# Mixture-of-experts stage: last pipelined turn shortened, so that no token gather, transpose or weight split runs for a block past the end

A Trainium2 kernel in raw Bass, reviewed for correctness before it was run.

## The reference

~~~python
import math
import jax, jax.numpy as jnp
from jax import lax
import numpy as np
D_MODEL = 1024
BATCH = 1
SEQ = 2048
DEPTH = 1
CHUNK = 64
NORM_EPS = 1e-6
POOL_WIDTH = D_MODEL // 4
POOL_WINDOWS = (2, 4, 8, 16)
POOL_GROUPS = len(POOL_WINDOWS)
POOL_GROUP_DIM = POOL_WIDTH // POOL_GROUPS
ATTN_HEAD_DIM = 64
ATTN_HEADS = D_MODEL // 256
ATTN_V_DIM = 2 * ATTN_HEAD_DIM
ATTN_QK_WIDTH = ATTN_HEADS * 2 * ATTN_HEAD_DIM
ATTN_V_WIDTH = ATTN_HEADS * ATTN_V_DIM
ROPE_THETA = 10000.0
Q_BLOCK = 128
SSM_WIDTH = D_MODEL // 4
SSM_GROUP_DIM = 16
SSM_GROUPS = SSM_WIDTH // SSM_GROUP_DIM
SSM_STATE = 64
DT_MIN = 0.001
DT_MAX = 0.1
IN_WIDTH = POOL_WIDTH + 2 * ATTN_QK_WIDTH + ATTN_V_WIDTH + SSM_WIDTH
N_BRANCHES = 3
MOE_GROUPS = 4
EXPERTS_PER_GROUP = 8
N_EXPERTS = MOE_GROUPS * EXPERTS_PER_GROUP
TOP_K_EXPERT = 2
EXPERT_FF = 512
MOE_BLOCK = 128
kernel_name = "hybrid_chunk_causal_pool_diffattn_s5_hmoe"
def rmsnorm(x, g):
    xf = x.astype(jnp.float32)
    y = xf * lax.rsqrt(jnp.mean(xf * xf, axis=-1, keepdims=True) + NORM_EPS)
    return (y * g.astype(jnp.float32)).astype(x.dtype)
def modulate(h, shift, scale):
    return h * (1.0 + scale[:, None, :]) + shift[:, None, :]
def rope_tables(positions):
    inv = ROPE_THETA ** (-jnp.arange(0, ATTN_HEAD_DIM, 2, dtype=jnp.float32) / ATTN_HEAD_DIM)
    ang = positions.astype(jnp.float32)[..., None] * inv
    return jnp.cos(ang)[:, :, None, None, :], jnp.sin(ang)[:, :, None, None, :]
def apply_rope(t, cos, sin):
    t1, t2 = jnp.split(t, 2, axis=-1)
    return jnp.concatenate([t1 * cos - t2 * sin, t2 * cos + t1 * sin], axis=-1)
def pool_mixer(u, pool_w, pool_scale):
    B, S, _ = u.shape
    ug = u.astype(jnp.float32).reshape(B, S, POOL_GROUPS, POOL_GROUP_DIM)
    cs = jnp.cumsum(ug, axis=1)
    t = jnp.arange(1, S + 1, dtype=jnp.float32)
    outs = []
    for g, w in enumerate(POOL_WINDOWS):
        cg = cs[:, :, g]
        prev = jnp.pad(cg, ((0, 0), (w, 0), (0, 0)))[:, :S]
        cnt = jnp.minimum(t, float(w))[None, :, None]
        outs.append((cg - prev) / cnt - ug[:, :, g])
    pooled = jnp.stack(outs, axis=2)
    y = jnp.einsum('bsgc,gcd->bsgd', pooled, pool_w.astype(jnp.float32)).reshape(B, S, POOL_WIDTH)
    return (y * pool_scale.astype(jnp.float32)).astype(u.dtype)
def diff_attention(q, k, v, cos, sin, q_g, k_g, lq1, lk1, lq2, lk2, subln_g, lambda_init):
    B, S, _ = q.shape
    H, dh, E = ATTN_HEADS, ATTN_HEAD_DIM, ATTN_V_DIM
    qf = rmsnorm(q.astype(jnp.float32).reshape(B, S, H, 2, dh), q_g)
    kf = rmsnorm(k.astype(jnp.float32).reshape(B, S, H, 2, dh), k_g)
    vf = v.astype(jnp.float32).reshape(B, S, H, E)
    qf = apply_rope(qf, cos, sin) * (dh ** -0.5)
    kf = apply_rope(kf, cos, sin)
    lam = (jnp.exp(jnp.sum(lq1.astype(jnp.float32) * lk1.astype(jnp.float32)))
           - jnp.exp(jnp.sum(lq2.astype(jnp.float32) * lk2.astype(jnp.float32))) + lambda_init)
    nb = S // Q_BLOCK
    qb = jnp.moveaxis(qf.reshape(B, nb, Q_BLOCK, H, 2, dh), 1, 0)
    k_chunk = jnp.arange(S) // CHUNK
    def block(args):
        qi, i = args
        s = jnp.einsum('bqhmd,bkhmd->bhmqk', qi, kf)
        q_chunk = (i * Q_BLOCK + jnp.arange(Q_BLOCK)) // CHUNK
        mask = k_chunk[None, :] <= q_chunk[:, None]
        p = jax.nn.softmax(jnp.where(mask, s, -1e30), axis=-1)
        a = p[:, :, 0] - lam * p[:, :, 1]
        return jnp.einsum('bhqk,bkhe->bqhe', a, vf)
    o = lax.map(block, (qb, jnp.arange(nb)))
    o = jnp.moveaxis(o, 0, 1).reshape(B, S, H, E)
    o = rmsnorm(o, subln_g) * (1.0 - lambda_init)
    return o.reshape(B, S, H * E).astype(q.dtype)
def ssm_mixer(u, lam_re, lam_im, log_dt, b_re, b_im, c_re, c_im, d_skip, glu_w, glu_b):
    B, S, _ = u.shape
    f32 = jnp.float32
    uf = u.astype(f32)
    ug = uf.reshape(B, S, SSM_GROUPS, SSM_GROUP_DIM)
    lr, li = lam_re.astype(f32), lam_im.astype(f32)
    dt = jnp.exp(log_dt.astype(f32))[:, None]
    mag = jnp.exp(lr * dt)
    ar, ai = mag * jnp.cos(li * dt), mag * jnp.sin(li * dt)
    nr, ni = ar - 1.0, ai
    den = lr * lr + li * li
    kr, ki = (nr * lr + ni * li) / den, (ni * lr - nr * li) / den
    br, bi = b_re.astype(f32), b_im.astype(f32)
    bbr = kr[..., None] * br - ki[..., None] * bi
    bbi = kr[..., None] * bi + ki[..., None] * br
    bur = jnp.einsum('bsgc,gpc->bsgp', ug, bbr)
    bui = jnp.einsum('bsgc,gpc->bsgp', ug, bbi)
    a_r = jnp.broadcast_to(ar, bur.shape)
    a_i = jnp.broadcast_to(ai, bui.shape)
    def combine(e1, e2):
        a1r, a1i, b1r, b1i = e1
        a2r, a2i, b2r, b2i = e2
        return (a2r * a1r - a2i * a1i, a2r * a1i + a2i * a1r,
                a2r * b1r - a2i * b1i + b2r, a2r * b1i + a2i * b1r + b2i)
    _, _, xr, xi = lax.associative_scan(combine, (a_r, a_i, bur, bui), axis=1)
    y = (jnp.einsum('bsgp,gcp->bsgc', xr, c_re.astype(f32))
         - jnp.einsum('bsgp,gcp->bsgc', xi, c_im.astype(f32))).reshape(B, S, SSM_WIDTH)
    y = jax.nn.gelu(y + d_skip.astype(f32) * uf)
    y = y * jax.nn.sigmoid(y @ glu_w.astype(f32) + glu_b.astype(f32))
    return y.astype(u.dtype)
def moe_dispatch(ht, e_idx, e_w, w1, w3, w2):
    T, D = ht.shape
    n_slots = T * TOP_K_EXPERT
    e_flat = e_idx.reshape(-1)
    w_flat = e_w.reshape(-1)
    tok_flat = jnp.repeat(jnp.arange(T, dtype=jnp.int32), TOP_K_EXPERT)
    order = jnp.argsort(e_flat)
    e_s, tok_s, w_s = e_flat[order], tok_flat[order], w_flat[order]
    counts = jnp.zeros((N_EXPERTS,), jnp.int32).at[e_flat].add(1)
    padded = (counts + MOE_BLOCK - 1) // MOE_BLOCK * MOE_BLOCK
    start = jnp.cumsum(counts) - counts
    pend = jnp.cumsum(padded)
    pstart = pend - padded
    dest = pstart[e_s] + (jnp.arange(n_slots, dtype=jnp.int32) - start[e_s])
    L = n_slots + N_EXPERTS * MOE_BLOCK
    nblk = L // MOE_BLOCK
    buf_tok = jnp.zeros((L,), jnp.int32).at[dest].set(tok_s)
    buf_w = jnp.zeros((L,), w_s.dtype).at[dest].set(w_s)
    blk_start = jnp.arange(nblk, dtype=jnp.int32) * MOE_BLOCK
    blk_e = jnp.minimum(jnp.sum(pend[None, :] <= blk_start[:, None], axis=1), N_EXPERTS - 1)
    xb = ht[buf_tok].reshape(nblk, MOE_BLOCK, D)
    def run_block(args):
        xblk, e = args
        return (jax.nn.silu(xblk @ w1[e]) * (xblk @ w3[e])) @ w2[e]
    yb = lax.map(run_block, (xb, blk_e)).reshape(L, D)
    return jnp.zeros((T, D), yb.dtype).at[buf_tok].add(yb * buf_w[:, None].astype(yb.dtype))
def hier_moe(h, rg_w, rg_b, re_w, re_b, w1, w3, w2):
    B, S, D = h.shape
    ht = h.reshape(B * S, D)
    T = B * S
    pg = jax.nn.softmax((ht @ rg_w).astype(jnp.float32) + rg_b.astype(jnp.float32), axis=-1)
    pg_top, g_idx = lax.top_k(pg, 1)
    el = ((ht @ re_w).astype(jnp.float32) + re_b.astype(jnp.float32)).reshape(T, MOE_GROUPS, EXPERTS_PER_GROUP)
    el_sel = jnp.take_along_axis(el, g_idx[:, :, None], axis=1)[:, 0]
    pe = jax.nn.softmax(el_sel, axis=-1)
    pe_top, e_local = lax.top_k(pe, TOP_K_EXPERT)
    w = pg_top * pe_top / jnp.sum(pe_top, axis=-1, keepdims=True)
    e_idx = g_idx * EXPERTS_PER_GROUP + e_local
    return moe_dispatch(ht, e_idx, w, w1, w3, w2).reshape(B, S, D)
def setup_inputs(seed: int = 0) -> dict:
    key = jax.random.key(seed)
    ks = jax.random.split(key, 40)
    f32 = jnp.float32
    L, D = DEPTH, D_MODEL
    def nrm(k, shape, scale):
        return jax.random.normal(k, shape, f32) * scale
    x = nrm(ks[0], (BATCH, SEQ, D), 1.0)
    c = nrm(ks[1], (BATCH, D), 1.0)
    start = jax.random.randint(ks[2], (BATCH, 1), 0, 16384, dtype=jnp.int32)
    positions = start + jnp.arange(SEQ, dtype=jnp.int32)[None, :]
    n = jnp.arange(SSM_STATE, dtype=f32)
    return {
        "x": x,
        "c": c,
        "positions": positions,
        "ada_w": nrm(ks[3], (L, D, 6 * D), 0.5 * D ** -0.5),
        "ada_b": nrm(ks[4], (L, 6 * D), 0.01),
        "norm1_g": 1.0 + nrm(ks[5], (L, D), 0.02),
        "w_in": nrm(ks[6], (L, D, IN_WIDTH), D ** -0.5),
        "pool_w": nrm(ks[7], (L, POOL_GROUPS, POOL_GROUP_DIM, POOL_GROUP_DIM), POOL_GROUP_DIM ** -0.5),
        "pool_scale": 1.0 + nrm(ks[8], (L, POOL_WIDTH), 0.02),
        "q_norm_g": 1.0 + nrm(ks[9], (L, ATTN_HEAD_DIM), 0.02),
        "k_norm_g": 1.0 + nrm(ks[10], (L, ATTN_HEAD_DIM), 0.02),
        "lambda_q1": nrm(ks[11], (L, ATTN_HEAD_DIM), 0.1),
        "lambda_k1": nrm(ks[12], (L, ATTN_HEAD_DIM), 0.1),
        "lambda_q2": nrm(ks[13], (L, ATTN_HEAD_DIM), 0.1),
        "lambda_k2": nrm(ks[14], (L, ATTN_HEAD_DIM), 0.1),
        "subln_g": 1.0 + nrm(ks[15], (L, ATTN_V_DIM), 0.02),
        "lam_re": -0.5 + nrm(ks[16], (L, SSM_GROUPS, SSM_STATE), 0.01),
        "lam_im": math.pi * n + nrm(ks[17], (L, SSM_GROUPS, SSM_STATE), 0.01),
        "log_dt": jax.random.uniform(ks[18], (L, SSM_GROUPS), f32, math.log(DT_MIN), math.log(DT_MAX)),
        "b_re": nrm(ks[19], (L, SSM_GROUPS, SSM_STATE, SSM_GROUP_DIM), (2 * SSM_GROUP_DIM) ** -0.5),
        "b_im": nrm(ks[20], (L, SSM_GROUPS, SSM_STATE, SSM_GROUP_DIM), (2 * SSM_GROUP_DIM) ** -0.5),
        "c_re": nrm(ks[21], (L, SSM_GROUPS, SSM_GROUP_DIM, SSM_STATE), (2 * SSM_STATE) ** -0.5),
        "c_im": nrm(ks[22], (L, SSM_GROUPS, SSM_GROUP_DIM, SSM_STATE), (2 * SSM_STATE) ** -0.5),
        "d_skip": nrm(ks[23], (L, SSM_WIDTH), 1.0),
        "glu_w": nrm(ks[24], (L, SSM_WIDTH, SSM_WIDTH), SSM_WIDTH ** -0.5),
        "glu_b": nrm(ks[25], (L, SSM_WIDTH), 0.01),
        "proj_a": nrm(ks[26], (L, POOL_WIDTH, D), POOL_WIDTH ** -0.5),
        "proj_b": nrm(ks[27], (L, ATTN_V_WIDTH, D), ATTN_V_WIDTH ** -0.5),
        "proj_c": nrm(ks[28], (L, SSM_WIDTH, D), SSM_WIDTH ** -0.5),
        "gate_w": nrm(ks[29], (L, D, N_BRANCHES * D), D ** -0.5),
        "gate_b": nrm(ks[30], (L, N_BRANCHES * D), 0.01),
        "w_out": nrm(ks[31], (L, D, D), D ** -0.5),
        "norm2_g": 1.0 + nrm(ks[32], (L, D), 0.02),
        "router_g_w": nrm(ks[33], (L, D, MOE_GROUPS), D ** -0.5),
        "router_g_b": nrm(ks[34], (L, MOE_GROUPS), 0.01),
        "router_e_w": nrm(ks[35], (L, D, N_EXPERTS), D ** -0.5),
        "router_e_b": nrm(ks[36], (L, N_EXPERTS), 0.01),
        "moe_w1": nrm(ks[37], (L, N_EXPERTS, D, EXPERT_FF), D ** -0.5),
        "moe_w3": nrm(ks[38], (L, N_EXPERTS, D, EXPERT_FF), D ** -0.5),
        "moe_w2": nrm(ks[39], (L, N_EXPERTS, EXPERT_FF, D), EXPERT_FF ** -0.5),
    }
def reference(x, c, positions, ada_w, ada_b, norm1_g, w_in, pool_w, pool_scale,
              q_norm_g, k_norm_g, lambda_q1, lambda_k1, lambda_q2, lambda_k2, subln_g,
              lam_re, lam_im, log_dt, b_re, b_im, c_re, c_im, d_skip, glu_w, glu_b,
              proj_a, proj_b, proj_c, gate_w, gate_b, w_out, norm2_g,
              router_g_w, router_g_b, router_e_w, router_e_b, moe_w1, moe_w3, moe_w2):
    cos, sin = rope_tables(positions)
    c_act = jax.nn.silu(c)
    splits = [POOL_WIDTH, POOL_WIDTH + ATTN_QK_WIDTH, POOL_WIDTH + 2 * ATTN_QK_WIDTH,
              POOL_WIDTH + 2 * ATTN_QK_WIDTH + ATTN_V_WIDTH]
    for l in range(DEPTH):
        lambda_init = 0.8 - 0.6 * math.exp(-0.3 * l)
        mod = c_act @ ada_w[l] + ada_b[l]
        sh1, sc1, g1, sh2, sc2, g2 = jnp.split(mod, 6, axis=-1)
        h = modulate(rmsnorm(x, norm1_g[l]), sh1, sc1)
        z = h @ w_in[l]
        u_a, q, k, v, u_c = jnp.split(z, splits, axis=-1)
        ya = pool_mixer(u_a, pool_w[l], pool_scale[l])
        yb = diff_attention(q, k, v, cos, sin, q_norm_g[l], k_norm_g[l], lambda_q1[l], lambda_k1[l],
                            lambda_q2[l], lambda_k2[l], subln_g[l], lambda_init)
        yc = ssm_mixer(u_c, lam_re[l], lam_im[l], log_dt[l], b_re[l], b_im[l], c_re[l], c_im[l],
                       d_skip[l], glu_w[l], glu_b[l])
        ga, gb, gc = jnp.split(jax.nn.sigmoid(h @ gate_w[l] + gate_b[l]), N_BRANCHES, axis=-1)
        mixed = ga * (ya @ proj_a[l]) + gb * (yb @ proj_b[l]) + gc * (yc @ proj_c[l])
        x = x + g1[:, None, :] * (mixed @ w_out[l])
        h2 = modulate(rmsnorm(x, norm2_g[l]), sh2, sc2)
        x = x + g2[:, None, :] * hier_moe(h2, router_g_w[l], router_g_b[l], router_e_w[l], router_e_b[l],
                                          moe_w1[l], moe_w3[l], moe_w2[l])
    return x
_drawn_inputs = setup_inputs
def setup_inputs(seed=0):
    import zlib
    import numpy as np
    out = dict(_drawn_inputs(seed))
    spreads = {}
    factors = {'ada_b': 4.331,
     'norm1_g': 8.0,
     'pool_scale': 8.0,
     'q_norm_g': 8.0,
     'k_norm_g': 8.0,
     'lambda_q1': 4.368,
     'lambda_k1': 8.0,
     'lambda_q2': 8.0,
     'lambda_k2': 8.0,
     'subln_g': 55.953,
     'lam_re': 64.0,
     'lam_im': 55.96,
     'log_dt': 64.0,
     'b_re': 64.0,
     'b_im': 64.0,
     'c_re': 64.0,
     'c_im': 64.0,
     'glu_b': 200.0,
     'gate_b': 22.645,
     'norm2_g': 4.737,
     'router_g_b': 22.708,
     'router_e_b': 26.451}
    for name, (base, spread) in spreads.items():
        noise = np.random.default_rng([zlib.crc32(name.encode()), seed]).standard_normal(out[name].shape)
        drawn = base * np.exp(spread * noise) if base else spread * noise
        out[name] = __import__('jax').numpy.asarray(drawn.astype(out[name].dtype))
    for name, factor in factors.items():
        out[name] = (out[name] * factor).astype(out[name].dtype)
    return out
~~~

## The kernel before

This version passed the check below.

Parts that the change does not touch are left out, as marked.

~~~python
import math
from contextlib import ExitStack
import numpy as np
import concourse.bass as bass
from concourse import mybir
F32 = mybir.dt.float32
F32R = mybir.dt.float32r
I32 = mybir.dt.int32
U32 = mybir.dt.uint32
ALU = mybir.AluOpType
ACT = mybir.ActivationFunctionType
AX = mybir.AxisListType.X
P = 128
T = 2048
D = 1024
KD = D // P
NT = T // P
TB = T // 512
EPS = 1e-6
HEADS = 4
DH = 64
POOL_W = 256
QK_W = 512
SSM_W = 256
# ... lines 25 to 28 left out
IN_W = C0 + SSM_W
LAMBDA_INIT = 0.8 - 0.6 * math.exp(-0.3 * 0)
NEG = -1e30
GROUPS = 16
SL = 8
SC = T // SL
NE = 32
FF = 512
NB_OUT = 66
CONSTS = {}
# ... lines 39 to 44 left out
CONST_W = _at
# ... lines 46 to 77 left out
KEPT = []
class Stage:
# ... lines 80 to 85 left out
    def sb(self, name, shape, dt=F32):
        return self.ctx.enter_context(self.nc.sbuf_tensor(f"{self.name}_{name}", shape, dt))
    def ps(self, name, shape):
        return self.ctx.enter_context(self.nc.psum_tensor(f"{self.name}_{name}", shape, F32))
    def sem(self, name):
        s = self.ctx.enter_context(self.nc.semaphore(f"{self.name}_{name}"))
        self.sems.append(s)
        return s
    def kept_sem(self, name):
        s = self.nc.semaphore(f"{self.name}_{name}")
# ... lines 96 to 137 left out
def stage_attention(nc, g, h_hi, h_lo, late_hi, late_lo, wt):
    RING = 3
    CH, NU = 6, 12
# ... lines 141 to 150 left out
    NP = len(pairs)
    def turns_before(item):
        return item // NT * NP + first_pair[item % NT]
    with Stage(nc, "att") as s:
# ... lines 155 to 158 left out
        S = s.sb("S", [P, RING, 2, T])
# ... lines 160 to 531 left out
class GateFill:
    def __init__(self, nc, g, sems, tiles, h_hi, h_lo, c0, count, ring, last=False, crossed=False):
        self.nc, self.g, self.tiles, self.h_hi, self.h_lo = nc, g, tiles, h_hi, h_lo
        self.c0, self.count, self.ring, self.last = c0, count, ring, last
        self.bank = [sems.ps("gate_bank0", [P, 512]), sems.ps("gate_bank1", [P, 512])]
        self.raw_ready, self.w_high, self.w_split = sems.sem("raw_ready"), sems.sem("w_high"), sems.sem("w_split")
        self.summed, self.placed = sems.sem("gate_summed"), sems.sem("gate_placed")
        self.stored = [sems.sem("gate_stored0"), sems.sem("gate_stored1")]
        self.loads = count - 2 if last else count
        self.crossed = crossed
    def unit(self, u):
# ... lines 543 to 548 left out
    def load_next(self, sp, j):
        if self.last and j + 2 >= self.count:
            return
        sp.wait_ge(self.w_split, j + 1)
# ... lines 553 to 561 left out
    def wait_all(self, sp):
        sp.wait_ge(self.raw_ready, 16 * self.loads)
        for b in range(2):
            sp.wait_ge(self.stored[b], 16 * self.count)
    def higher(self, act, j):
        if self.last and j + 1 >= self.count:
            return
        if j >= 1:
# ... lines 570 to 580 left out
    def out(self, act, u):
# ... lines 582 to 584 left out
        self.nc.scalar.activation(self.tiles["out"][:, u % 2, :], self.bank[u % 2][:], ACT.Identity,
                                  bias=self.tiles["gb"][:, self.c0 + self.unit(u)[0]:self.c0 + self.unit(u)[0] + 1]).then_inc(self.placed, 1)
        if u % 2 == 1 and u // 2 + 1 < self.count:
            self.higher(act, u // 2 + 1)
    def group(self, pe, n):
# ... lines 590 to 602 left out
def stage_pool(nc, g, uc, tiles, h_hi, h_lo):
    with Stage(nc, "pooling") as s:
# ... lines 605 to 607 left out
        A, B = s.sb("A", [P, T]), s.sb("B", [P, T])
# ... lines 609 to 717 left out
def stage_ssm(nc, g, uc, ycT, tiles, h_hi, h_lo):
    GU = 4
    LEVELS = (SC - 1).bit_length()
    with Stage(nc, "ssm") as s:
        UY = s.sb("UY", [P, 2, GROUPS, SL * 16])
# ... lines 723 to 737 left out
        E = s.sb("E", [P, GU, 2 * SL, 16])
# ... lines 739 to 742 left out
        TT = s.sb("TT", [P, GU, P])
        X = s.sb("X", [P, GU, SC + 1])
        RJ, R, ucp, U = (ycT[:].rearrange("p a n -> p (a n)")[:, i * 1024:(i + 1) * 1024] for i in range(4))
        RJ = RJ.rearrange("p (a b n) -> p a b n", a=2, b=GU)
        R = R.rearrange("p (a b n) -> p a b n", a=2, b=GU)
        ucp = ucp.rearrange("p (a b n) -> p a b n", a=2, b=GU)
        U = U.rearrange("p (b n) -> p b n", b=GU)
# ... lines 750 to 759 left out
        TURNS = GROUPS // GU
        G2 = 2 * math.sqrt(2 / math.pi)
        units = [(hc, f, i0) for hc in range(2) for f in range(2) for i0 in (0, 4)]
        fill = GateFill(nc, g, s, tiles, h_hi, h_lo, 3, 21, 0, last=True)
        with nc.Block() as block:
            @block.sync
# ... lines 766 to 1150 left out
def stage_project(nc, g, rooms, h_hi, h_lo, wt):
    NZ, NF = 7, 8
# ... lines 1153 to 1155 left out
    NC = len(chunks)
    units = [(c, tb) for tb in range(TB) for c in range(2)] + [(c, tb) for c in range(2, NC) for tb in range(TB)]
    is_z = [chunks[c][0] == "z" for c, _ in units]
    order = [is_z[:n].count(is_z[n]) for n in range(len(units))]
    NU, NT8 = len(units), TB * KD
    x_t = g["x"][0].rearrange("(t p) n -> p t n", p=P)
# ... lines 1162 to 1164 left out
    ROW_AT = (16, 20, 24, 27)
    XR, AR, W = 8, 7, 2 * D
# ... lines 1167 to 1174 left out
    with Stage(nc, "project") as s:
# ... lines 1176 to 1198 left out
        early_ready = [s.sem(f"early_ready{i}") for i in range(AR)]
        x_ready = [s.sem(f"x_ready{i}") for i in range(XR)]
        z_stored = [s.sem("z_stored0"), s.sem("z_stored1")]
        qk_stored = [s.sem("qk_stored0"), s.sem("qk_stored1")]
# ... lines 1203 to 1205 left out
        with nc.Block() as block:
            @block.sync
            def _(sp):
                def load_early(k):
                    sp.dma_start(early[k % AR], g["ada_w"][0][k * P:(k + 1) * P, 0:W]).then_inc(early_ready[k % AR], 16)
                def load_x(i):
                    sp.dma_start(x[:, i % XR, :], x_t[:, i, :]).then_inc(x_ready[i % XR], 16)
                def load_w(c):
                    src = w_in[:, :, chunks[c][1] * P:(chunks[c][1] + 1) * P] if c < NC else gate_w[:, :, (c - NC) * P:(c - NC + 1) * P]
# ... lines 1215 to 1273 left out
                for n in range(4, NU + 2):
# ... lines 1275 to 1293 left out
                    if n == 30:
                        sp.dma_start(g["late_hi"], h_hi[1][:].bitcast(F32)).then_inc(q["kept"], 16)
                        sp.dma_start(g["late_lo"], h_lo[1][:].bitcast(F32)).then_inc(q["kept"], 16)
                    if n >= 2 and not is_z[n - 2]:
                        store_qk(n - 2)
                    if n < NU and is_z[n]:
# ... lines 1300 to 1308 left out
            def _(pool):
                nc.gpsimd.memset(eps[:], EPS).then_inc(q["biased"], 1)
                nc.gpsimd.memset(half_pi[:], math.pi / 2).then_inc(q["biased"], 1)
                for i in range(NT):
                    if not on_dve(i):
                        pool.wait_ge(f["reduced"], i + 1)
                        nc.gpsimd.tensor_scalar(x[:, i % XR, :], x[:, i % XR, :], ss[:, i:i + 1], None, ALU.mult).then_inc(f["scaled_pool"], 1)
# ... lines 1316 to 1322 left out
                for n in range(NU):
                    if not is_z[n]:
                        low(n)
            @block.tensor
            def _(pe):
# ... lines 1328 to 1338 left out
                def mean(n):
# ... lines 1340 to 1343 left out
                    pe.matmul(bank[4 + m % 2][:], const(g, "half"), sq2[:, m % 2, :], start=True, stop=True).then_inc(q["meaned"], 1)
                def turn(n):
                    tb, k = n // KD, n % KD
                    if k == 0:
# ... lines 1348 to 1375 left out
                for n in range(KD):
                    turn(n)
                pe.wait_ge(f["col_ready"], 1)
                for n in range(KD, NT8):
                    turn(n)
                    tb, k = n // KD - 1, n % KD
                    products(2 * tb + k // 4, k % 4 * 2, k % 4 * 2 + 2)
                for n in range(2 * TB - 2, NU + 2):
                    if n in ROW_AT:
                        row(ROW_AT.index(n))
                    if n < NU:
                        products(n, 0, KD)
                    if 1 <= n <= NU and not is_z[n - 1]:
                        mean(n - 1)
            @block.scalar
            def _(act):
# ... lines 1392 to 1394 left out
                def square_x(i):
                    act.wait_ge(x_ready[i % XR], 16 * (i // XR + 1))
                    if i >= 1:
                        act.wait_ge(f["squared"], i)
# ... lines 1399 to 1464 left out
                for n in range(2 * TB - 2, NU + 2):
                    if n >= 2 and not is_z[n - 2]:
                        high(n - 2)
                    if n == 11:
# ... lines 1469 to 1476 left out
                    if n < NU and is_z[n]:
                        place_z(n)
                    if n < NU and not is_z[n]:
                        square(n)
                    if 1 <= n <= NU and not is_z[n - 1]:
                        root(n - 1)
                    if n < NU and not is_z[n]:
                        swap(n)
            @block.vector
            def _(dve):
# ... lines 1487 to 1582 left out
                for n in range(2 * TB - 2, NU + 2):
# ... lines 1584 to 1598 left out
                    for m in range(pieces_by(n - 1), pieces_by(n)):
                        sum_ada(m)
                    if 1 <= n <= NU and not is_z[n - 1]:
                        norm(n - 1)
                    if n < NU and not is_z[n]:
                        rope(n)
        s.end()
def stage_merge_out(nc, g, lg, r):
    NU = KD * TB
    PIECES = 2 * KD
    RAW = 8
# ... lines 1610 to 1615 left out
    with Stage(nc, "out") as s:
# ... lines 1617 to 1658 left out
        RX = 3
# ... lines 1660 to 1664 left out
        q.update({n: s.sem(n) for n in names.split()})
        x_ready = [s.sem(f"x_ready{i}") for i in range(RX)]
        x1_stored = [s.sem(f"x1_stored{i}") for i in range(RX)]
        h2_stored = [s.sem("h2_stored0"), s.sem("h2_stored1")]
        with ExitStack() as first:
            sg = first.enter_context(nc.sbuf_tensor("out_sg", [P, 3, 3, 512], F32))
            mx = first.enter_context(nc.sbuf_tensor("out_mx", [P, 2, 512], F32))
            mx_hi = first.enter_context(nc.sbuf_tensor("out_mx_hi", [P, 2, 512], F32R))
            mx_lo = first.enter_context(nc.sbuf_tensor("out_mx_lo", [P, 2, 512], F32R))
# ... lines 1674 to 1683 left out
        with nc.Block() as block:
            @block.sync
            def _(sp):
# ... lines 1687 to 1694 left out
                def load_x(i):
                    sp.dma_start(x[:, i % RX, :], x_t[:, i, :]).then_inc(x_ready[i % RX], 16)
                for n in range(RAW):
                    load_piece(sp, n)
# ... lines 1699 to 1761 left out
            def _(pe):
# ... lines 1763 to 1781 left out
                def product(i, nh):
# ... lines 1783 to 1797 left out
                    mm.then_inc(q["summed"], 1)
                def turn(i):
                    pe.wait_ge(q["shifted"], i + 1)
                    for half in range(2):
# ... lines 1802 to 1825 left out
                for i in range(NT + 2):
                    if i < NT:
                        turn(i)
                    if i + 2 < NT:
                        product(i + 2, 0)
# ... lines 1831 to 1893 left out
            def _(dve):
# ... lines 1895 to 1930 left out
                def add(i):
                    dve.wait_ge(x_ready[i % RX], 16 * (i // RX + 1))
                    for nh in range(2):
                        dve.wait_ge(q["summed"], 2 * i + nh + 1)
# ... lines 1935 to 1946 left out
                tt, ts = nc.vector.tensor_tensor, nc.vector.tensor_scalar
                part = lambda at, n, last: r["routes"][:, at:at + n].rearrange("p (t e) -> p t e", e=last)
                all_cand, all_em, all_top = part(2080, 16, 4), part(2112, 128, NE), part(2240, 32, 8)
                all_at, ef, all_best = part(2272, 32, 8).bitcast(U32), part(2304, 8, 4), r["routes"][:, 2312:2316]
# ... lines 1951 to 2008 left out
def stage_moe(nc, g, r, lg):
    w1, w3 = (g[n][0].rearrange("e (k p) n -> e p k n", p=P) for n in ("moe_w1", "moe_w3"))
    w2 = g["moe_w2"][0].rearrange("e (k p) n -> e p k n", p=P)
    KF = FF // P
    W13, SLOT, SLOTS = KD * FF, 2 * KD * FF, 3
    W2_AT, SLOTS2 = SLOTS * SLOT, 2
    NBK, LAST = NB_OUT, 4
    R, PW, P13, P2, KS = 5, 1024, 8, 2, 2
    PP = P13 + P2
    h2 = g["h2"]
    with Stage(nc, "moe") as s:
# ... lines 2020 to 2022 left out
        W = s.sb("W", [P, W2_AT + SLOTS2 * W13])
# ... lines 2024 to 2038 left out
        def scratch(*shape, dt=F32):
            n = math.prod(shape)
            v = W[:, room[0]:room[0] + n]
            room[0] += n
            if dt is not F32:
                v = v.bitcast(dt)
            return v.rearrange("p (a b) -> p a b", b=shape[-1]) if len(shape) == 2 else v
# ... lines 2046 to 2056 left out
        yb = [s.ps(f"yb{i}", [P, 512]) for i in range(2)]
        names = ("w13_high w2_high w1_low w3_low w2_low used block_done idx_copied x_turned x_high x_split "
                 "gated silued hidden h_turned h_high h_split y_placed go gathering finished "
                 "dve_done ranked owned owners hot slots_made blk_made row_ready row_copied y_free out_stored first_made spread acc_done y_made").split()
        q = {n: s.sem(n) for n in names}
        ready = {n: s.sem(f"{n}_ready") for n in ("w1", "w3", "w2")}
        x_ready = s.kept_sem("x_ready")
        acc_added = s.kept_sem("acc_added")
        rows_in, rows_out = s.kept_sem("rows_in"), s.kept_sem("rows_out")
        def blocks_left(eng):
            return eng.value_load(r["blk"][0:1, 288:289], min_val=NE - LAST, max_val=64 - LAST)
        def expert(eng, b):
            return eng.value_load(r["blk"][0:1, bass.ds(b, 1)], min_val=0, max_val=NE - 1)
# ... lines 2070 to 2077 left out
        def slot(p, first=False):
            return p % R if first else (p + P13) % R
        with nc.Block() as block:
            @block.sync
            def _(sp):
# ... lines 2083 to 2090 left out
                def next_13(e, u):
                    end = blocks_to(e - SLOTS)
                    for n in ("w1", "w3"):
                        sp.wait_ge(ready[n], e * 16)
                        sp.sem_inc(q["go"], 1)
                        sp.wait_ge(q[n + "_low"], end * 4)
                        sp.sem_inc(q["go"], 1)
                        load(n, e, u)
                def next_2(e, u):
                    end = blocks_to(e - SLOTS2)
                    sp.wait_ge(ready["w2"], e * 16)
                    sp.sem_inc(q["go"], 1)
                    sp.wait_ge(q["block_done"], end)
                    sp.sem_inc(q["go"], 1)
                    load("w2", e, u)
                for n in parts:
                    load(n, 0, 0)
                sp.dma_start(row[:], g["rows"][3:4, :].broadcast_to([P, D])).then_inc(q["row_ready"], 16)
                sp.wait_ge(q["blk_made"], 3)
                sp.wait_ge(x_ready, 16)
                for e in range(1, SLOTS):
                    for n in ("w1", "w3"):
# ... lines 2113 to 2135 left out
            def _(pe):
                def turn_x(b):
                    pe.wait_ge(x_ready, b * 16 + 16)
                    for half in range(2):
                        for j in range(4):
# ... lines 2141 to 2143 left out
                def products_13(b, first=False):
                    pe.wait_ge(q["x_split"], b * 2 + 2)
                    for p in range(P13):
                        pe.wait_ge(q["w1_low" if p < 4 else "w3_low"], b * 4 + (p % 4 + 1))
                        at = slot(p, first)
                        for j in range(2):
# ... lines 2150 to 2153 left out
                            mm = pe.matmul(to[:], xT_lo[:, k, :], w_hi[:, at, part], start=False, stop=k == KD - 1)
                        mm.then_inc(q["used"], 1)
                def turn_h(b):
                    pe.wait_ge(q["hidden"], b + 1)
                    for k in range(KF):
                        mm = pe.transpose(htb[:, k * P:(k + 1) * P], hm[:, k * P:(k + 1) * P], ident)
                    mm.then_inc(q["h_turned"], 1)
                def product_2(b):
# ... lines 2162 to 2164 left out
                    for k in range(KF):
                        if k < KS:
                            pe.wait_ge(q["w2_low"], b * P2 + (k + 1))
                            at = slot(P13 + k)
                        for nh in range(2):
                            part = slice(nh * 512, nh * 512 + 512)
# ... lines 2171 to 2177 left out
                        if k < KS:
                            mm.then_inc(q["used"], 1)
                    mm.then_inc(q["block_done"], 1)
                pe.matmul(h3b[:, 0:NE], const(g, "ones"), before[:, NT, :], start=True, stop=True).then_inc(q["ranked"], 1)
                pe.matmul(h1b[:], const(g, "before"), M.rearrange("p t e -> p (t e)"), start=True, stop=False)
                pe.matmul(h1b[:], const(g, "ones"), before[:, 0:NT, :].rearrange("p t e -> p (t e)"), start=False, stop=True).then_inc(q["ranked"], 1)
                pe.wait_ge(q["owned"], 1)
                pe.matmul(htb[0:1, 0:P], owner, ident, start=True, stop=True).then_inc(q["owners"], 1)
                pe.matmul(htb[0:1, P:2 * P], third_of, ident, start=True, stop=True).then_inc(q["owners"], 1)
                for a in range(2):
                    pe.wait_ge(q["hot"], 2 * a + 1)
                    for t in range(NT):
                        if t == NT // 2:
                            pe.wait_ge(q["hot"], 2 * a + 2)
                        mm = pe.matmul(yb[0][:, 0:2 * NBK], slot_hot[a][:, t, :], block_hot[a][:, t, :], start=a + t == 0, stop=a * NT + t == 2 * NT - 1)
                mm.then_inc(q["hot"], 1)
                pe.wait_ge(q["blk_made"], 3)
                count = blocks_left(pe)
                turn_x(0)
                pe.wait_ge(q["slots_made"], 3)
                pe.matmul(yb[1][:, 0:NBK], first_row[:], tokens_f[:], start=True, stop=True)
                pe.matmul(yb[1][:, NBK:2 * NBK], first_row[:], slot_w[:], start=True, stop=True).then_inc(q["spread"], 1)
                products_13(0, True)
                turn_x(1)
                turn_h(0)
                def turn(b):
                    products_13(b)
                    turn_x(b + 1)
                    product_2(b - 1)
                    turn_h(b)
                with pe.Fori(0, count) as i:
                    turn(i + 1)
                for n in range(LAST - 1):
                    turn(count + (n + 1))
                pe.wait_ge(q["w3_low"], count * 4 + (4 * LAST + R - 4))
                pe.sem_inc(q["used"], P13)
                product_2(count + (LAST - 1))
            @block.scalar
            def _(act):
                def high_13(b, at, e, ps, first=False):
                    for p in ps:
                        if p in (0, 4):
                            act.wait_ge(ready["w1" if p == 0 else "w3"], e * 16 + 16)
                        if not first:
                            act.wait_ge(q["used"], b * PP + (p - 6))
                        elif p >= R:
                            act.wait_ge(q["used"], p - R + 1)
                        nc.scalar.copy(w_hi[:, slot(p, first), :], raw(at, p)).then_inc(q["w13_high"], 1)
                def high_2(b, e, k):
                    if k == 0:
                        act.wait_ge(ready["w2"], e * 16 + 16)
                    act.wait_ge(q["used"], b * PP + (P13 + k + 4))
                    nc.scalar.copy(w_hi[:, slot(P13 + k), :], raw_2(place_2(e), k)).then_inc(q["w2_high"], 1)
                def place_x(b):
                    act.wait_ge(q["x_turned"], b + 1)
                    for half in range(2):
                        nc.scalar.copy(xT_hi[:, half * 4:half * 4 + 4, :], xb[half][:].rearrange("p (a n) -> p a n", n=P)).then_inc(q["x_high"], 1)
                def gate(b, first=False):
                    act.wait_ge(q["used"], 4 if first else b * PP + 2)
                    if not first:
                        act.wait_ge(q["h_turned"], b)
                    nc.scalar.activation(hm[:], h1b[:], ACT.Sigmoid).then_inc(q["gated"], 1)
                def place_h(b):
                    act.wait_ge(q["h_turned"], b + 1)
                    nc.scalar.copy(hT_hi[:].rearrange("p k n -> p (k n)"), htb[:, :KS * P]).then_inc(q["h_high"], 1)
                    nc.scalar.copy(hT[:].rearrange("p k n -> p (k n)"), htb[:, KS * P:]).then_inc(q["h_high"], 1)
                high_13(0, 0, 0, range(R), first=True)
                act.wait_ge(q["blk_made"], 3)
                count = blocks_left(act)
                place_x(0)
                high_13(0, 0, 0, range(R, P13), first=True)
                at, e = place(act, 1), expert(act, 1)
                high_13(1, at, e, range(0, 1))
                gate(0, True)
                high_13(1, at, e, range(1, 3))
                place_x(1)
                high_13(1, at, e, range(3, R))
                place_h(0)
                high_13(1, at, e, range(R, P13))
                def turn(b, last=False):
                    e = expert(act, b - 1)
                    high_2(b - 1, e, 0)
                    gate(b)
                    high_2(b - 1, e, 1)
                    if last:
                        act.wait_ge(q["acc_done"], 1)
                        for n in range(4):
                            rows = slice(n * (T // 4), (n + 1) * (T // 4))
                            act.dma_start(g["out"][0][rows, :].rearrange("(p a) n -> p (a n)", p=P),
                                          g["acc"][rows, :].rearrange("(p a) n -> p (a n)", p=P)).then_inc(q["out_stored"], 16)
                    at, e = place(act, b + 1), expert(act, b + 1)
                    high_13(b + 1, at, e, range(0, 3))
                    place_x(b + 1)
                    high_13(b + 1, at, e, range(3, R))
                    place_h(b)
                    high_13(b + 1, at, e, range(R, P13))
                with act.Fori(0, count) as i:
                    turn(i + 1)
                for n in range(LAST - 1):
                    turn(count + (n + 1), n == 0)
                e = expert(act, count + (LAST - 1))
                for k in range(P2):
                    high_2(count + (LAST - 1), e, k)
            @block.vector
            def _(dve):
                def low_13(b, at, ps, first=False):
                    for p in ps:
                        dve.wait_ge(q["w13_high"], b * P13 + (p + 1))
                        own = slot(p, first)
                        nc.vector.tensor_tensor(w_lo[:, own, :], raw(at, p), w_hi[:, own, :].bitcast(F32), ALU.subtract).then_inc(q["w1_low" if p < 4 else "w3_low"], 1)
                def low_2(b, e, k):
                    dve.wait_ge(q["w2_high"], b * P2 + (k + 1))
                    own = slot(P13 + k)
                    nc.vector.tensor_tensor(w_lo[:, own, :], raw_2(place_2(e), k), w_hi[:, own, :].bitcast(F32), ALU.subtract).then_inc(q["w2_low"], 1)
                def split_x(b):
                    for half in range(2):
                        dve.wait_ge(q["x_high"], b * 2 + (half + 1))
                        part = slice(half * 4, half * 4 + 4)
                        nc.vector.tensor_tensor(xT_lo[:, part, :], xb[half][:].rearrange("p (a n) -> p a n", n=P),
                                                xT_hi[:, part, :].bitcast(F32), ALU.subtract).then_inc(q["x_split"], 1)
                def silu(b):
                    dve.wait_ge(q["gated"], b + 1)
                    nc.vector.tensor_tensor(hm[:], hm[:], h1b[:], ALU.mult).then_inc(q["silued"], 1)
                def hidden(b, first=False):
                    dve.wait_ge(q["silued"], b + 1)
                    dve.wait_ge(q["used"], 8 if first else b * PP + 6)
                    nc.vector.tensor_tensor(hm[:], hm[:], h3b[:], ALU.mult).then_inc(q["hidden"], 1)
                def split_h(b):
                    dve.wait_ge(q["h_high"], b * 2 + 2)
                    nc.vector.tensor_tensor(hT_lo[:].rearrange("p k n -> p (k n)"), htb[:, :KS * P],
                                            hT_hi[:].rearrange("p k n -> p (k n)").bitcast(F32), ALU.subtract).then_inc(q["h_split"], 1)
                def place_own(b, n):
                    to = (y, y2)[n % 2]
                    dve.wait_ge(q["block_done"], b + 1)
# ... lines 2312 to 2380 left out
                nc.vector.tensor_copy(r["blk"][0:1, 2 * P:2 * P + NE], ends[0:1, :]).then_inc(q["blk_made"], 1)
                ts(r["blk"][0:1, 288:289], ends[0:1, NE - 1:NE], float(LAST), None, ALU.subtract).then_inc(q["blk_made"], 1)
                dve.wait_ge(q["hot"], 5)
                link(ts(tokens_f[:], yb[0][:, 0:NBK], 1.0, None, ALU.subtract))
# ... lines 2385 to 2392 left out
                dve.wait_ge(q["row_ready"], 16)
                count = blocks_left(dve)
                low_13(0, 0, range(R), first=True)
                split_x(0)
                low_13(0, 0, range(R, P13), first=True)
                at = place(dve, 1)
                low_13(1, at, range(0, 1))
                silu(0)
                low_13(1, at, range(1, 2))
                hidden(0, True)
                low_13(1, at, range(2, 3))
                split_x(1)
                low_13(1, at, range(3, R))
                split_h(0)
                low_13(1, at, range(R, P13))
                dve.wait_ge(q["spread"], 1)
                link(ts(rest[:], tokens_f[:], 0.0, None, ALU.is_lt))
                for to, frm, of in ((own_w, slot_w, yb[1][:, NBK:2 * NBK]), (tokens_f, tokens_f, yb[1][:, 0:NBK])):
                    link(tt(row_part[:], of, rest[:], ALU.mult))
                    link(tt(to[:], frm[:], row_part[:], ALU.add))
                link(tt(tokens_f[:], tokens_f[:], rest[:], ALU.add))
                ts(own_tok[:], tokens_f[:], 0.0, None, ALU.max).then_inc(q["slots_made"], 1)
                def turn(b, n=None):
                    e = expert(dve, b - 1)
                    low_2(b - 1, e, 0)
                    silu(b)
                    low_2(b - 1, e, 1)
                    at = place(dve, b + 1)
                    low_13(b + 1, at, range(0, 2))
                    hidden(b)
                    low_13(b + 1, at, range(2, 3))
                    split_x(b + 1)
                    low_13(b + 1, at, range(3, R))
                    if n is None:
                        place_y(b - 1)
                    else:
                        place_own(b - 1, n)
                    split_h(b)
                    low_13(b + 1, at, range(R, P13))
                with dve.Fori(0, count) as i:
                    turn(i + 1)
                for n in range(LAST - 1):
                    turn(count + (n + 1), n)
                e = expert(dve, count + (LAST - 1))
                for k in range(P2):
                    low_2(count + (LAST - 1), e, k)
                place_own(count + (LAST - 1), LAST - 1)
            @block.gpsimd
            def _(pool):
                def gather(b, first=False, table=own_tok):
                    if not first:
                        pool.wait_ge(q["x_turned"], b)
                    nc.gpsimd.tensor_copy(idx[:], table[:, bass.ds(b, 1)]).then_inc(q["idx_copied"], 1)
                    pool.wait_ge(q["idx_copied"], b + 1)
                    pool.sem_inc(q["gathering"], 1)
                    pool.indirect_dma_start(out=x[:], out_offset=None, in_=h2,
                                            in_offset=bass.IndirectOffsetOnAxis(ap=idx[:, 0:1], axis=0)).then_inc(x_ready, 16)
                def add_rows(b):
                    nc.gpsimd.tensor_copy(to_row[:], slot_row[:, bass.ds(b, 1)]).then_inc(q["row_copied"], 1)
                    pool.wait_ge(q["y_placed"], b * 2 + 4)
                    pool.sem_inc(q["gathering"], 1)
                    pool.wait_ge(q["row_copied"], b + 1)
                    pool.sem_inc(q["gathering"], 1)
                    pool.indirect_dma_start(out=g["acc"], out_offset=bass.IndirectOffsetOnAxis(ap=to_row[:, 0:1], axis=0), in_=y[:],
                                            in_offset=None, compute_op=ALU.add).then_inc(acc_added, 16)
                    pool.wait_ge(acc_added, b * 16 + 16)
                    pool.sem_inc(q["y_free"], 1)
                pool.sem_inc(q["y_free"], 1)
                pool.sem_inc(q["y_placed"], 2)
                pool.wait_ge(q["slots_made"], 1)
                gather(0, True, slot_tok)
                pool.wait_ge(q["blk_made"], 3)
                count = blocks_left(pool)
                gather(1, table=slot_tok)
                pool.wait_ge(q["slots_made"], 2)
                gather(2, table=slot_tok)
                pool.wait_ge(q["slots_made"], 4)
                with pool.Fori(0, count) as i:
                    gather(i + 3)
                    add_rows(i)
                pool.sem_inc(q["acc_done"], 1)
                def write_rows(b, n):
                    frm = (y, y2)[n % 2]
                    nc.gpsimd.tensor_copy(to_row[:], own_tok[:, bass.ds(b, 1)]).then_inc(q["row_copied"], 1)
                    if n == 0:
                        pool.wait_ge(q["out_stored"], 64)
                    pool.wait_ge(q["y_placed"], b * 2 + 4)
                    pool.sem_inc(q["gathering"], 1)
                    pool.wait_ge(q["row_copied"], b + 1)
                    pool.sem_inc(q["gathering"], 1)
                    pool.indirect_dma_start(out=frm[:], out_offset=None, in_=g["out"][0],
                                            in_offset=bass.IndirectOffsetOnAxis(ap=to_row[:, 0:1], axis=0), compute_op=ALU.add).then_inc(rows_in, 16)
                    pool.wait_ge(rows_in, 16 * (n + 1))
                    pool.indirect_dma_start(out=g["out"][0], out_offset=bass.IndirectOffsetOnAxis(ap=to_row[:, 0:1], axis=0), in_=frm[:],
                                            in_offset=None).then_inc(rows_out, 16)
                    pool.wait_ge(rows_out, 16 * (n + 1))
                for n in range(LAST):
                    b = count + n
                    if n < LAST - 1:
                        gather(b + 3)
                    write_rows(b, n)
                pool.sem_inc(q["finished"], 1)
                pool.wait_ge(x_ready, count * 16 + 16 * (LAST + 2))
                pool.sem_inc(q["finished"], 1)
        s.end()
INPUTS = ("x c positions ada_w ada_b norm1_g w_in pool_w pool_scale q_norm_g k_norm_g lambda_q1 lambda_k1 lambda_q2 lambda_k2 "
          "subln_g lam_re lam_im log_dt b_re b_im c_re c_im d_skip glu_w glu_b proj_a proj_b proj_c gate_w gate_b w_out norm2_g "
          "router_g_w router_g_b router_e_w router_e_b moe_w1 moe_w3 moe_w2").split()
def program(nc, g):
    g["rows"] = nc.dram_tensor("rows", (4, D), F32, kind="Internal").ap()
    for n in ("y_hi", "y_lo", "mix_hi", "mix_lo"):
        g[n] = nc.dram_tensor(n, (P, KD, T), F32, kind="Internal").ap()
    g["zT"] = nc.dram_tensor("zT", (IN_W // P, P, T), F32, kind="Internal").ap()
    for n in ("qk_hi", "qk_lo"):
        g[n] = nc.dram_tensor(n, (2 * HEADS, P, T), F32, kind="Internal").ap()
    for n in ("late_hi", "late_lo"):
        g[n] = nc.dram_tensor(n, (P, KD, T // 2), F32, kind="Internal").ap()
    g["gateT"] = nc.dram_tensor("gateT", (3 * KD, P, T), F32, kind="Internal").ap()
    g["h2"] = nc.dram_tensor("h2", (T, D), F32, kind="Internal").ap()
    g["acc"] = nc.dram_tensor("acc", (T + P, D), F32, kind="Internal").ap()
    with ExitStack() as keep:
        def sb(name, shape, dt=F32, ctx=keep):
            return ctx.enter_context(nc.sbuf_tensor(name, shape, dt))
        consts_room = ExitStack()
        g["consts"] = consts_room.enter_context(nc.sbuf_tensor("consts", [P, CONST_W], F32, side="right"))
        g["ccol"] = sb("ccol", [P, KD])
        g["gate_bias"], g["att_gcol"] = sb("gate_bias", [P, 3 * KD]), sb("att_gcol", [P, 2])
        shared_room, weight_room = ExitStack(), ExitStack()
        with nc.sbuf_tensor("early0", [P, KD * D], F32) as early0:
# ... lines 2522 to 2524 left out
        with ExitStack() as halves:
# ... lines 2526 to 2528 left out
            with nc.sbuf_tensor("early1", [P, KD * D], F32) as early1:
                pass
            with nc.sbuf_tensor("h_lo1", [P, KD, T // 2], F32R) as h_lo1:
                g["att_lq"] = weight_room.enter_context(nc.sbuf_tensor("att_lq", [P, 4, DH], F32, side="right"))
                wt = weight_tiles(lambda name, shape, dt=F32: weight_room.enter_context(nc.sbuf_tensor(name, shape, dt, side="right")))
# ... lines 2534 to 2547 left out
def moe_part(nc, g, sb):
    r = {"wt": sb("wt", [P, 2, NT]), "dest": sb("dest", [P, 2, NT], U32), "blk": sb("blk", [1, 289], I32), "rb": sb("rb", [P, 36]),
         "eg": sb("eg", [P, NT, 4]), "sm": sb("sm", [P, NT])}
    with nc.sbuf_tensor("routes", [P, 4096], F32) as routes:
        r["routes"] = routes
    part = lambda at, n, last: r["routes"][:, at:at + n].rearrange("p (t e) -> p t e", e=last)
    r["hot"], r["picked"], r["before"] = [part(a * 512, 512, NE) for a in range(2)], part(1024, 512, NE), part(1536, 544, NE)
    spent = CONSTS["half"][0]
# ... lines 2556 to 2558 left out
def kernel(**inputs):
# ... lines 2560 to 2564 left out
    for name in INPUTS:
        a = _np.ascontiguousarray(inputs[name])
        arrays[f"in_{name}"] = a
        g[name] = nc.dram_tensor(f"in_{name}", a.shape, mybir.dt.from_np(a.dtype), kind="ExternalInput").ap()
    pack = constant_pack()
    arrays["const_pack"] = pack
    g["const_pack"] = nc.dram_tensor("const_pack", pack.shape, F32, kind="ExternalInput").ap()
    g["out"] = nc.dram_tensor("out", (1, T, D), F32, kind="ExternalOutput").ap()
# ... lines 2573 to 2576 left out
~~~

## The change

The expert pipeline prepares block b + 1 during turn b, so its last turn used to gather, transpose and split weights for a block that does not exist. This version gives the last turn its own short form on the tensor, scalar and vector engines, which prepares nothing past block count + 3. The tensor engine still adds the eight `used` counts that the missing block would have given, now inside that turn, so the closing `high_2` waits keep their formula. Two surplus gathers disappear and the final `x_ready` total drops to match.

~~~diff
--- before.py
+++ after.py
@@ -2199,19 +2199,20 @@
                 pe.matmul(yb[1][:, NBK:2 * NBK], first_row[:], slot_w[:], start=True, stop=True).then_inc(q["spread"], 1)
                 products_13(0, True)
                 turn_x(1)
                 turn_h(0)
-                def turn(b):
+                def turn(b, final=False):
                     products_13(b)
-                    turn_x(b + 1)
+                    if not final:
+                        turn_x(b + 1)
                     product_2(b - 1)
+                    if final:
+                        pe.sem_inc(q["used"], P13)
                     turn_h(b)
                 with pe.Fori(0, count) as i:
                     turn(i + 1)
                 for n in range(LAST - 1):
-                    turn(count + (n + 1))
-                pe.wait_ge(q["w3_low"], count * 4 + (4 * LAST + R - 4))
-                pe.sem_inc(q["used"], P13)
+                    turn(count + (n + 1), n == LAST - 2)
                 product_2(count + (LAST - 1))
             @block.scalar
             def _(act):
                 def high_13(b, at, e, ps, first=False):
@@ -2253,9 +2254,9 @@
                 place_x(1)
                 high_13(1, at, e, range(3, R))
                 place_h(0)
                 high_13(1, at, e, range(R, P13))
-                def turn(b, last=False):
+                def turn(b, last=False, final=False):
                     e = expert(act, b - 1)
                     high_2(b - 1, e, 0)
                     gate(b)
                     high_2(b - 1, e, 1)
@@ -2264,8 +2265,11 @@
                         for n in range(4):
                             rows = slice(n * (T // 4), (n + 1) * (T // 4))
                             act.dma_start(g["out"][0][rows, :].rearrange("(p a) n -> p (a n)", p=P),
                                           g["acc"][rows, :].rearrange("(p a) n -> p (a n)", p=P)).then_inc(q["out_stored"], 16)
+                    if final:
+                        place_h(b)
+                        return
                     at, e = place(act, b + 1), expert(act, b + 1)
                     high_13(b + 1, at, e, range(0, 3))
                     place_x(b + 1)
                     high_13(b + 1, at, e, range(3, R))
@@ -2273,9 +2277,9 @@
                     high_13(b + 1, at, e, range(R, P13))
                 with act.Fori(0, count) as i:
                     turn(i + 1)
                 for n in range(LAST - 1):
-                    turn(count + (n + 1), n == 0)
+                    turn(count + (n + 1), n == 0, n == LAST - 2)
                 e = expert(act, count + (LAST - 1))
                 for k in range(P2):
                     high_2(count + (LAST - 1), e, k)
             @block.vector
@@ -2416,8 +2420,13 @@
                     e = expert(dve, b - 1)
                     low_2(b - 1, e, 0)
                     silu(b)
                     low_2(b - 1, e, 1)
+                    if n == LAST - 2:
+                        hidden(b)
+                        place_own(b - 1, n)
+                        split_h(b)
+                        return
                     at = place(dve, b + 1)
                     low_13(b + 1, at, range(0, 2))
                     hidden(b)
                     low_13(b + 1, at, range(2, 3))
@@ -2487,13 +2496,13 @@
                                             in_offset=None).then_inc(rows_out, 16)
                     pool.wait_ge(rows_out, 16 * (n + 1))
                 for n in range(LAST):
                     b = count + n
-                    if n < LAST - 1:
+                    if n < LAST - 3:
                         gather(b + 3)
                     write_rows(b, n)
                 pool.sem_inc(q["finished"], 1)
-                pool.wait_ge(x_ready, count * 16 + 16 * (LAST + 2))
+                pool.wait_ge(x_ready, count * 16 + 16 * LAST)
                 pool.sem_inc(q["finished"], 1)
         s.end()
 INPUTS = ("x c positions ada_w ada_b norm1_g w_in pool_w pool_scale q_norm_g k_norm_g lambda_q1 lambda_k1 lambda_q2 lambda_k2 "
           "subln_g lam_re lam_im log_dt b_re b_im c_re c_im d_skip glu_w glu_b proj_a proj_b proj_c gate_w gate_b w_out norm2_g "
~~~

## The check

The check is the build for the chip, then a run in the instruction-level simulator with its race detector on. The run must end, and the outputs must be finite and agree with the reference within bounds. The ways it can end:

A. it passes
B. a data race: two accesses to the same memory (SBUF, PSUM or DRAM) that nothing orders, a PSUM bank conflict among them
C. a semaphore race: a wait that different increments can meet, or an increment or clear that is not ordered with a wait and can change what the wait sees
D. deadlock or hang: instructions wait on each other for ever, whether the build finds the cycle, the simulator stops, or the run times out
E. NaN or inf turns up in an output or on the way
F. wrong values: finite, but they differ from the reference by more than the check allows
G. a read of memory that was never written or still holds another tile's data, or an access out of bounds
H. the build refuses the kernel: no space, an operand or instruction that the hardware rules do not allow, or a check of the builder such as low-precision accumulation
I. the chip stops the program with an error

## The review, before the run

Let b = count + 3 be the last block, with PP = 10, P13 = 8, R = 5.

**Gathers and `x_ready`.** Gathers 0, 1 and 2 come first, the loop issues 3 to count + 2, and `if n < LAST - 3` issues only count + 3. That is count + 4 gathers, which matches `count * 16 + 16 * LAST`. `turn_x` reaches block count + 3 in turn count + 2, so every `x_turned` wait is met. Safe.

**Weights and splits.** `high_13`, `low_13`, `place_x` and `split_x` reach block count + 3 in turn count + 2. `w1_low` and `w3_low` end at 4·(count + 4). The sync engine's visible waits, `end * 4` with `end = blocks_to(e - SLOTS)`, cannot exceed that. Safe.

**Vector branch.** `n == LAST - 2` selects n = 2, and None in the loop never matches. The order `hidden`, `place_own`, `split_h` is kept. No wait cycle appears.

**Reuse of `y`.** The old `split_x(count + 4)` also delayed `place_own(count + 2, 2)` until `write_rows(count, 0)` had finished. `place_own(count + 3, 3)` never had that help for `y2`, so an explicit wait probably sits in the lines not shown.

**Ring slots 1 and 2.** `high_2(b, e, k)` now overwrites slots last read by `product_2(b - 1)`. The scalar engine first runs `place_h(b)`, which waits `h_turned >= b + 1`. Those transposes follow `product_2(b - 1)` on the tensor engine, and matmuls complete in order, so the slots are free. `low_2` follows through `w2_high`. `hT_hi`, `hT_lo` and `htb` are ordered the same way. No data race there.

**The `used` count.** It is 10b − 2 before `products_13(b)`, 10b + 6 after it, and 10b + 8 after `product_2(b - 1)`. The added 8 gives 10b + 16, and `high_2` needs 10b + 12 and 10b + 13. The totals work, so there is no hang.

**Order of the added 8.** This place deserves the least trust. `pe.sem_inc(q["used"], P13)` now directly follows matmuls, with no wait between. The Trainium skill's PSUM page says that a sequencer instruction's increment waits only for earlier matmuls to be dispatched, not completed.

The old code waited on `w3_low` for piece 4 of the next block. That also placed the increment after `hidden(b)` and after all the real `used` increments before it.

The waits that can still be open when the increment fires are these:
- `gate(b)` and both `high_2(b - 1)` waits are closed, because `product_2(b - 1)` waits on `w2_low`, which comes after them.
- `hidden(b)` on the vector engine waits `used >= b * PP + 6`. It comes after `low_2(b - 1, e, 1)` in program order, so the `w2_low` wait does not cover it. The wait that would cover it is `pe.wait_ge(q["hidden"], b + 1)` in `turn_h(b)`, and the increment stands before that call.

When `w2_low` lets the tensor engine go on, only 10b + 3 is guaranteed, from the second `high_2` wait. Adding 8 gives 10b + 11, above the 10b + 6 that `hidden(b)` needs. Pieces 5 to 7, which complete `h3b`, may still be running. Two different sets of increments can therefore meet this wait, and a read of unfinished `h3b` could follow.

The doubt is whether the checker orders a tensor-engine `sem_inc` behind earlier matmul completions. The vector code's use of `link(...)` and the scalar engine's wait on its own `squared` suggest that program order on one engine does not count as completion. If the checker does treat the increments as one ordered stream, the kernel passes. Moving the increment after `turn_h(b)` would close the gap.

**Numerics and legality.** Real blocks keep their arithmetic, and no new operand form appears.

A 36%, B 8%, C 47%, D 3%, E 1%, F 2%, G 1%, H 1%, I 1%

Forecast: C.

## The result

The version failed with a semaphore race.

~~~text
SemaphoreRace: PE (I-20896) increments semaphore 188:moe_used from 478 to 486 and is not ordered after DVE (I-22508)'s wait for it >= 476, which can be met by PE (I-20820) (incremented it to 474), PE (I-20827) (incremented it to 475), PE (I-20834) (incremented it to 476) and also by this update: on hardware the wait may pass after either.
~~~

## The repair

A later version passed the same check. Against the failing version:

~~~diff
--- before.py
+++ after.py
@@ -2199,21 +2199,21 @@
                 pe.matmul(yb[1][:, NBK:2 * NBK], first_row[:], slot_w[:], start=True, stop=True).then_inc(q["spread"], 1)
                 products_13(0, True)
                 turn_x(1)
                 turn_h(0)
                 def turn(b, final=False):
                     products_13(b)
                     if not final:
                         turn_x(b + 1)
                     product_2(b - 1)
+                    turn_h(b)
                     if final:
                         pe.sem_inc(q["used"], P13)
-                    turn_h(b)
                 with pe.Fori(0, count) as i:
                     turn(i + 1)
                 for n in range(LAST - 1):
                     turn(count + (n + 1), n == LAST - 2)
                 product_2(count + (LAST - 1))
             @block.scalar
             def _(act):
                 def high_13(b, at, e, ps, first=False):
                     for p in ps:
~~~

## Why

**What the number means.** `hidden(b)` on the vector engine waits `b * PP + 6` counts of `used`. With PP = 10 the reported `>= 476` gives b = 47. The final turn is `turn(count + (n + 1), n == LAST - 2)`, so b = count + 3 and count = 44 in this run.

On the tensor engine, `used` stands at 10b − 2 = 468 before `products_13(47)`. Its eight pieces raise it to 476, and the two counts of `product_2(46)` raise it to 478. Then `pe.sem_inc(q["used"], P13)` makes it 486. "From 478 to 486" is therefore the added 8 of the final turn.

**The fault.** In the failing version that increment stands after `product_2(b - 1)` and before `turn_h(b)`. Nothing there makes it wait until `hidden(47)` has passed its own wait.

The last printed wait before it on the tensor engine is for `w2_low`, inside `product_2`. The vector engine raises `w2_low` in `low_2(b - 1, e, 1)`, which stands before `hidden(b)` in its program. The wait in `hidden(b)` may still be open when the tensor engine goes on.

**Why three increments are named.** The second `high_2(46, e, k)` waits `b * PP + (P13 + k + 4)`, which is 460 + 13 = 473. That reaches the vector engine through `w2_high`, so 473 is already sure when `hidden(47)` begins to wait. The increments to 474, 475 and 476 are pieces 5, 6 and 7 of `products_13(47)`, and they are still open.

They meet the wait in the intended way. The 8 can meet it too: 473 + 8 = 481, above 476. This is what the message says: the wait "may pass after either".

**Why the version before was safe.** It first waited for `w3_low` to reach `count * 4 + (4 * LAST + R - 4)`. That is 4(b + 1) + 1, the first w3 piece of the block past the end.

The vector engine made that piece after `hidden(b)`. The scalar engine's copy for it waited `used >= (b + 1) * PP + (4 - 6)` = 10b + 8 = 478. So that line put the 8 behind both the last `hidden` wait and the 478 real counts before it. The increment also stood after the whole last turn, and so behind the `hidden` wait in `turn_h(b)` as well. The change dropped the `w3_low` wait with the work that raised it, and moved the increment in front of `turn_h(b)`, so neither order was left.

**The repair.** It moves `turn_h(b)` ahead of the increment. `turn_h` begins with `pe.wait_ge(q["hidden"], b + 1)`. The vector instruction that raises `hidden` runs only after `hidden(b)` has passed its `used` wait, so the 8 can no longer meet that wait.

This is a cure: it adds the missing order and leaves the count at 486. The next waits, `high_2(47)` for 482 and 483, come after `place_h(47)`. That waits for `h_turned`, raised by transposes behind `product_2(46)`. By then all 478 real counts are in, and only the 8 can meet them. No cycle arises, because `hidden(47)` needs just 476.

The short branches on the scalar and vector engines, the fewer gathers and the new `x_ready` total are unchanged in the passing version. They are not the cause. For non-final turns the repair leaves the order as it was.

**Not settled.** The message puts the count at 478 when the 8 was added, so in the order it reports the three pieces had counted first. It does not show whether any value came out wrong.

## On a chip

It could do harm: the Trainium skill's PSUM page says that an increment on a sequencer instruction waits only for earlier matmuls to be dispatched, so `hidden` could read `h3b` while pieces 5 to 7 still write it, giving wrong values and possibly a bank collision. Whether the timing ever allows that was not run; the `w2_low` waits before the increment make only the pieces up to 4 sure.

## The review in hindsight

The review was right in letter and in place. The deciding step was to list each `used` wait that could still be open when the increment fires. It found that `hidden(b)` "comes after `low_2(b - 1, e, 1)` in program order, so the `w2_low` wait does not cover it."

Its figures match the tool's: 10b + 3 is 473, 10b + 6 is 476, and pieces 5 to 7 are the increments to 474, 475 and 476. Its suggested fix, the increment after `turn_h(b)`, is the one that passed.

It left open "whether the checker orders a tensor-engine `sem_inc` behind earlier matmul completions". The message answers this for the pair in question: the tool did not take the 8 to be ordered behind the three matmul increments as the wait sees them.

## What to carry to other kernels

When a bare increment stands in for work that was removed, list every wait on that semaphore and check that each lower one is known to have passed before the increment fires, or that the increment is ordered behind the counts that this wait needs; a right total is not enough. Before deleting a wait along with the work it watched, write down everything it ordered, here both the last `hidden` wait and the 478 counts before it; before moving an increment, list the waits it moves past, here the one in `turn_h(b)`. A sequencer increment behind matmuls on the same engine, with no covering wait or drain between, is not a completion signal, so check which wait, if any, puts it after the instructions whose waits it must not meet.
